# A change to a kernel

A Trainium2 kernel in Tile for eight cores. Each change is traced through the code before it is run; then its result is given, and at the end why.

## The inputs

From the reference program:

~~~python
D_MODEL = 1024
BATCH = 1
SEQ = 256
DEPTH = 2
N_A_LAYERS = DEPTH // 2
N_B_LAYERS = DEPTH - N_A_LAYERS
PLE_DIM = 256
NORM_EPS = 1e-6
GDN_HEADS = 8
GDN_HEAD_DIM = 128
GDN_KEY_DIM = GDN_HEADS * GDN_HEAD_DIM
GDN_VALUE_DIM = GDN_HEADS * GDN_HEAD_DIM
GDN_CONV = 4
GDN_CHUNK = 64
GDN_QKV_DIM = 2 * GDN_KEY_DIM + GDN_VALUE_DIM
GDN_IN_DIM = GDN_QKV_DIM + GDN_VALUE_DIM + 2 * GDN_HEADS
SB_Q_HEADS = 16
SB_KV_HEADS = 4
SB_GROUP = SB_Q_HEADS // SB_KV_HEADS
SB_HEAD_DIM = 64
SB_BLOCK = 128
MOE_GROUPS = 4
MOE_EXPERTS_PER_GROUP = 8
MOE_N_EXPERTS = MOE_GROUPS * MOE_EXPERTS_PER_GROUP
MOE_TOP_K = 2
MOE_D_EXPERT = 256
kernel_name = "yoco_gdn_stickbreak_hmoe"
~~~

The reference program's inputs, by name, type and shape, before any split over the cores:

~~~text
x: bfloat16 [1, 256, 1024]
p: bfloat16 [2, 1, 256, 256]
attn_norm: bfloat16 [2, 1024]
moe_norm: bfloat16 [2, 1024]
ple_norm: bfloat16 [2, 1024]
gdn_w_in: bfloat16 [1, 1024, 4112]
gdn_conv: bfloat16 [1, 4, 3072]
gdn_a_log: bfloat16 [1, 8]
gdn_dt_bias: bfloat16 [1, 8]
gdn_o_norm: bfloat16 [1, 128]
gdn_w_out: bfloat16 [1, 1024, 1024]
kv_norm: bfloat16 [1024]
w_kv: bfloat16 [1024, 512]
sb_w_q: bfloat16 [1, 1024, 1024]
sb_w_out: bfloat16 [1, 1024, 1024]
moe_w_group: bfloat16 [2, 1024, 4]
moe_b_group: bfloat16 [2, 4]
moe_w_expert: bfloat16 [2, 1024, 32]
moe_b_expert: bfloat16 [2, 32]
moe_w_gate: bfloat16 [2, 4, 8, 1024, 256]
moe_w_up: bfloat16 [2, 4, 8, 1024, 256]
moe_w_down: bfloat16 [2, 4, 8, 256, 1024]
ple_w_gate: bfloat16 [2, 1024, 1024]
ple_w_proj: bfloat16 [2, 256, 1024]
final_norm: bfloat16 [1024]
~~~

## The kernel

This version passes the check below. Parts that the changes do not touch are left out, as marked.

~~~python
import math
import concourse.bass as bass
from concourse import mybir
from concourse.masks import make_identity
BF = mybir.dt.bfloat16
HF = mybir.dt.float16
F32 = mybir.dt.float32
I32 = mybir.dt.int32
AF = mybir.ActivationFunctionType
OP = mybir.AluOpType
AX = mybir.AxisListType
ET = mybir.EngineType
# ... lines 13 to 37 left out
def kernel(tc, ins, outs):
    nc = tc.nc
    V, S, G, T, SY = nc.vector, nc.scalar, nc.gpsimd, nc.tensor, nc.sync
    out = outs[0]
    with (
        tc.sbuf_pool(name="w", bufs=1) as W,
        tc.sbuf_pool(name="a", bufs=1) as A,
        tc.psum_pool(name="ps", bufs=6) as PS,
        tc.manual_schedule(),
    ):
# ... lines 48 to 50 left out
        def bank(dt=F32):
            n = 512 if dt == F32 else 1024
            return PS.tile([128, n], dt, name="bank", tag="bank", bufs=6)
# ... lines 54 to 61 left out
        S.dma_start(out=sm1[:], in_=ins["attn_norm"][0].rearrange("(k p) -> k p", p=128))
        w_in = D.tile([128, 4, 8, 128], BF, name="w_in")
        w_ab16 = D.tile([128, 8, 16], BF, name="w_ab16")
        S.dma_start(out=w_ab16[:], in_=wiv[:, :, 4096:4112])
        sc2 = D.tile([128, 2], BF, name="sc2")
        S.dma_start(out=sc2[:, 0:1], in_=ins["gdn_a_log"][0:1, :].broadcast_to([128, 1]))
        S.dma_start(out=sc2[:, 1:2], in_=ins["gdn_dt_bias"][0:1, :].broadcast_to([128, 1]))
# ... lines 69 to 171 left out
        V.tensor_copy(out=idb[:], in_=idf[:])
        idh = A.tile([128, 128], HF, name="idh")
        V.tensor_copy(out=idh[:], in_=idf[:])
# ... lines 175 to 192 left out
        def select(dst, src, cmp, fill, cm, step, base=0):
            G.affine_select(
                out=dst,
# ... lines 196 to 232 left out
        V.tensor_scalar(out=m_lo2[:], in0=m_lo[:], scalar1=NEG, scalar2=None, op0=OP.add)
        def evac(i, out_, in_):
            if i % 2 == 0:
                S.copy(out=out_, in_=in_)
            else:
                V.tensor_copy(out=out_, in_=in_)
        def dummy(n, w=512, dst=None):
            p = bank() if dst is None else dst
            for _ in range(n):
                T.matmul(p[:, 0:w], lhsT=warm[:, 0:128], rhs=warm[:, 0:w], start=True, stop=True)
# ... lines 243 to 252 left out
        dummy(5)
# ... lines 254 to 264 left out
        S.activation(out=junk[:, 1], in_=x_sb[:, 1, :], func=AF.Square, accum_out=ss0[:, 1:2])
        psx = [bank(BF) for _ in range(4)]
        where = {0: (0, 0), 1: (0, 1), 2: (1, 0), 3: (1, 1), 4: (2, 0), 5: (2, 1), 6: (3, 0), 7: (3, 1)}
        ps = bank(BF)
        T.transpose(ps[:, 0:8], sm1[:], idb[0:8, 0:8])
        g0 = D.tile([128, 8], F32, name="g0")
        V.tensor_copy(out=g0[:], in_=ps[:, 0:8])
# ... lines 272 to 280 left out
        def x_out(k):
# ... lines 282 to 285 left out
            else:
                S.activation(out=xT[:, k, :], in_=src, func=AF.Copy, scale=g0[:, k : k + 1])
        for k in (0, 1, 4, 2):
            x_out(k)
        V.tensor_scalar(out=ms0[:], in0=ss0[:], scalar1=1.0 / 1024, scalar2=EPS, op0=OP.mult, op1=OP.add)
# ... lines 291 to 294 left out
        V.tensor_copy(out=scf[:], in_=sc2[:])
        dummy(2)
# ... lines 297 to 322 left out
        ps = bank(BF)
        T.transpose(ps[:, 0:12], smc[:], idb[0:12, 0:12])
# ... lines 325 to 327 left out
        S.activation(out=nea[:], in_=scf[:, 0:1], func=AF.Exp)
        S.copy(out=rrow0[:], in_=prr[:, 0:256])
# ... lines 330 to 332 left out
        V.tensor_tensor(out=u[:, 0, :].unsqueeze(2), in0=pabv[:, :, bass.ds(pid_v, 1)], in1=rc, op=OP.mult)
# ... lines 334 to 341 left out
        V.tensor_scalar(out=u[:, 0, :], in0=u[:, 0, :], scalar1=scf[:, 1:2], scalar2=None, op0=OP.add)
        V.tensor_scalar(out=u[:, 1, :], in0=u[:, 1, :], scalar1=80.0, scalar2=None, op0=OP.min)
        V.tensor_copy(out=gc[:], in_=ps[:, 0:12])
        au = D.tile([128, 2], F32, name="au")
        S.activation(out=au[:], in_=u[:, 0, :], func=AF.Abs)
        S.activation(out=au[:], in_=au[:], func=AF.Exp, scale=-1.0)
        lu = D.tile([128, 2], F32, name="lu")
        S.activation(out=lu[:], in_=au[:], func=AF.Ln, bias=onest[:], scale=1.0)
        S.preload_act_table_set("exp_and_others")
        bi = D.tile([128, 2], F32, name="bi")
        S.activation(out=bi[:], in_=u[:, 1, :], func=AF.Exp)
# ... lines 353 to 364 left out
        def silu_th(p, name):
            th = D.tile([128, 256], F32, name=name + "_th")
            S.activation(out=th[:], in_=p[:, 0:256], func=AF.Tanh, scale=0.5)
# ... lines 368 to 376 left out
        V.scalar_tensor_tensor(out=sp[:], in0=u[:, 0, :], scalar=0.0, in1=lu[:], op0=OP.max, op1=OP.add)
        gst = D.tile([128, 2], F32, name="gst")
        V.tensor_scalar(out=gst[:], in0=sp[:], scalar1=nea[:], scalar2=-1.0, op0=OP.mult, op1=OP.mult)
# ... lines 380 to 388 left out
        dummy(1)
# ... lines 390 to 392 left out
        V.tensor_copy(out=cols[:, 0, :], in_=pg[:, 0:2])
        V.tensor_scalar(out=cols[:, 1, :], in0=pg[:, 0:2], scalar1=-1.0, scalar2=None, op0=OP.mult)
        S.activation(out=ksq[:], in_=k2[:], func=AF.Square)
        V.tensor_scalar(out=bi[:], in0=bi[:], scalar1=-1.0, scalar2=-1.0, op0=OP.mult, op1=OP.add)
        def rowmat(dst, cs, masks):
            if masks is not None:
                T.matmul(dst, lhsT=idh[:], rhs=masks, start=True, stop=False)
            for i, c in enumerate(cs):
                T.matmul(
                    dst[:, i * 128 : i * 128 + 128],
# ... lines 403 to 430 left out
        V.tensor_scalar(out=kn[:], in0=psk[:, 0:2], scalar1=4 * EPS, scalar2=None, op0=OP.add)
        V.reciprocal(out=s2[:], in_=s2[:])
# ... lines 433 to 469 left out
        S.activation(out=e_out[:, 0:128], in_=pe_o[:, 0:128], func=AF.Exp, bias=cols[:, 0, 0:1])
        S.activation(out=e_out[:, 128:384], in_=pe_o[:, 128:384], func=AF.Exp, bias=cols[:, 0, 1:2])
        rs = D.tile([128, 2], F32, name="rs")
        V.scalar_tensor_tensor(out=rs[:], in0=kq[:], scalar=-0.5, in1=s2[:], op0=OP.mult, op1=OP.mult)
# ... lines 474 to 498 left out
        def l_out(dst, i):
            b = int(i > 0)
            V.scalar_tensor_tensor(
                out=dst, in0=pgi[i], scalar=s2[:, b : b + 1], in1=eo[i], op0=OP.mult, op1=OP.mult
# ... lines 503 to 517 left out
        for a in range(2):
            S.activation(
                out=pvr[:, a * 128 : a * 128 + 128],
                in_=pv[:, a * 128 : a * 128 + 128],
                func=AF.Copy,
                scale=rs[:, a : a + 1],
# ... lines 524 to 538 left out
        for b in range(2):
            T.matmul(p1[b][:, 0:128], lhsT=idh[:], rhs=B8[:, b, 1, :], start=True, stop=False)
            T.matmul(p1[b][:, 0:128], lhsT=B8[:, b, 0, :], rhs=B8[:, b, 1, :], start=False, stop=True)
            S.copy(out=TT[:, b], in_=p1[b][:, 0:128])
# ... lines 543 to 548 left out
        py = bank()
# ... lines 550 to 558 left out
        S.copy(out=Y1[:], in_=py[:, 0:384])
# ... lines 560 to 575 left out
        S.activation(out=ea[:, 0:256], in_=pe_a[:, 0:256], func=AF.Exp, bias=cols[:, 1, 0:1])
        S.activation(out=ea[:, 256:384], in_=pe_a[:, 256:384], func=AF.Exp, bias=cols[:, 1, 1:2])
        p1 = [bank() for _ in range(2)]
        py = bank()
# ... lines 580 to 588 left out
        S.copy(out=Y2[:], in_=py[:, 0:384])
        z_half(0)
        r0h = D.tile([128, 2], F32, name="r0h")
        V.tensor_scalar(out=r0h[:], in0=rstd0[:], scalar1=0.5, scalar2=None, op0=OP.mult)
        ms4 = D.tile([128, 2], F32, name="ms4")
        V.tensor_scalar(out=ms4[:], in0=ms0[:], scalar1=4.0, scalar2=None, op0=OP.mult)
# ... lines 595 to 598 left out
        py = bank()
# ... lines 600 to 602 left out
        V.tensor_copy(out=E4[:].rearrange("p b c -> p (b c)"), in_=p1[:, 0:256])
        zth = D.tile([128, 256], F32, name="zth")
        for a in range(2):
            sl = slice(a * 128, a * 128 + 128)
            S.activation(out=zth[:, sl], in_=pz_[:, sl], func=AF.Tanh, scale=r0h[:, a : a + 1])
        apply(py, [E2[:, b, 1] for b in range(2)], Y2)
        S.copy(out=Y3[:], in_=py[:, 0:384])
# ... lines 610 to 613 left out
        S.activation(out=qsq[:], in_=q2[:], func=AF.Square, scale=math.sqrt(128 * EPS))
        at = D.tile([128, 384], HF, name="at")
        V.tensor_tensor(out=at[:], in0=pgq[:, 0:384], in1=ea[:], op=OP.mult)
# ... lines 617 to 619 left out
        py = bank()
        apply(py, [E4[:, b] for b in range(2)], Y3)
        V.tensor_copy(out=X[:], in_=py[:, 0:384])
        V.scalar_tensor_tensor(out=zg[:], in0=zth[:], scalar=1.0, in1=pz_[:, 0:256], op0=OP.add, op1=OP.mult)
# ... lines 624 to 636 left out
        V.tensor_copy(out=MT[:], in_=pm[:, 0:128])
# ... lines 638 to 643 left out
        on = D.tile([128, 256], HF, name="on")
        o_pay = [A.tile([128, 128], HF, name=f"o_pay{a}") for a in range(2)]
        pot = [bank(HF) for _ in range(2)]
        def out_sq(a):
            S.activation(
# ... lines 649 to 651 left out
                scale=math.sqrt(1.0 / 128),
                accum_out=so[:, a : a + 1],
            )
            S.activation(
                out=ro[:, a : a + 1], in_=so[:, a : a + 1], func=AF.Ln, scale=ms4[:, a : a + 1], bias=qe[:, a : a + 1]
            )
            S.activation(out=ro[:, a : a + 1], in_=ro[:, a : a + 1], func=AF.Exp, scale=-0.5)
        onf = D.tile([128, 1], F32, name="onf")
        V.tensor_copy(out=onf[:], in_=onc[:])
        out_sq(0)
        out_sq(1)
        dummy(4)
        for a in range(2):
# ... lines 665 to 669 left out
            if a == 0:
                S.activation(out=o_pay[a][:], in_=pot[a][:, 0:128], func=AF.Copy, scale=onf[:])
# ... lines 672 to 674 left out
        V.tensor_copy(out=x_c[:], in_=x_sb[:, :, bass.ds(pid_v * 128, 128)])
        gd_pool.__exit__(None, None, None)
        late_pool = tc.sbuf_pool(name="late", bufs=1)
        L = late_pool.__enter__()
# ... lines 679 to 684 left out
        def open_link(dsts):
            cm = tc.collective(replica_groups=GROUPS, shared_outs=[whole(d) for d in dsts], sems=len(dsts))
            cc = cm.__enter__()
            link.append((cm, cc))
# ... lines 689 to 692 left out
        def exchange(moves):
            cc = link[0][1]
            incs = []
            for d, s_, kind, pat in moves:
                sem = links[id(d)]
                incs.append(
# ... lines 699 to 706 left out
        def alltoall(dst, src):
            exchange([(dst, src, "rearrange", "R p S f -> S p R f")])
# ... lines 709 to 718 left out
        def share_h(accs, gain, name, kfac, loads, during):
# ... lines 720 to 742 left out
            allgather([m for a in range(2) for m in ((hT[a], pay[a], ROWS), (sT[a], spay[a], SAME))])
            gate((pay[1] if name == "m1" else sq)[0:1, 0:2].bitcast(F32))
            loads()
            hl = A.tile([128, 2, 256], HF, name=name + "hl", tag="hl", bufs=2)
            for a in range(2):
                sl = slice(a * 128, a * 128 + 128)
                S.copy(out=hl[:, 0, sl], in_=accs[a][:, 0:128])
                V.tensor_tensor(out=hl[:, 1, sl], in0=accs[a][:, 0:128], in1=hl[:, 0, sl], op=OP.subtract)
            during(hl)
            r = []
            for a in range(2):
                ss = A.tile([128, 1], F32, name=f"{name}ss{a}", tag=f"sh_ss{a}", bufs=2)
                V.tensor_reduce(out=ss[:], in_=sT[a][:].rearrange("p r t -> p t r"), axis=AX.X, op=OP.add)
                r.append(A.tile([128, 1], F32, name=f"{name}r{a}", tag=f"sh_r{a}", bufs=2))
                G.tensor_tensor(out=r[a][:], in0=ss[:], in1=mhalf[:, 0:1], op=OP.pow)
            return hT, hl, r
        def residual(accs, hl, which=(0, 1)):
            for a in which:
                for i in range(2):
                    T.matmul(
                        accs[a][:, 0:128],
                        lhsT=idh[:],
                        rhs=hl[:, i, a * 128 : a * 128 + 128],
                        start=i == 0,
                        stop=False,
                    )
        esel = A.tile([32, 32, SLOTS], HF, name="esel")
        gk8 = A.tile([128, 8], BF, name="gk8")
        smT = A.tile([128, 4], F32, name="smT")
        slot = A.tile([128, 1], F32, name="slot")
        b_row = A.tile([128, 2, 36], F32, name="b_row")
        w_q2 = W.tile([128, 8, 128], HF, name="w_q2")
        w_k2 = W.tile([128, 8, 2, 64], HF, name="w_k2")
        w_v2 = W.tile([128, 8, 64], HF, name="w_v2")
        def prep():
            ps = bank(BF)
            T.transpose(ps[:, 0:4], sm2[:], idb[0:4, 0:4])
            ps2 = bank()
            T.matmul(
                ps2[:, 0:72], lhsT=ones_b[0:1, :], rhs=b_r[:].rearrange("p l n -> p (l n)"), start=True, stop=True
            )
            V.tensor_copy(out=smT[:], in_=ps[:, 0:4])
            V.tensor_copy(out=b_row[:].rearrange("p l n -> p (l n)"), in_=ps2[:, 0:72])
            merge_router(0)
            S.copy(out=esel[:], in_=idh[0:32, 0:32].unsqueeze(2).broadcast_to([32, 32, SLOTS]))
            V.scalar_tensor_tensor(
                out=u_rank[:], in0=idh[:], scalar=-SHIFT, in1=u_strict[:], op0=OP.mult, op1=OP.add
            )
            V.tensor_scalar(out=gk8[:], in0=gk[:, 0], scalar1=0.125, scalar2=None, op0=OP.mult)
            slot_i = L.tile([128, 1], I32, name="slot_i")
            G.iota(slot_i[:], [[0, 1]], base=0, channel_multiplier=1)
            V.tensor_scalar(out=slot_i[:], in0=slot_i[:], scalar1=SLOTS - 1, scalar2=None, op0=OP.bitwise_and)
            V.tensor_copy(out=slot[:], in_=slot_i[:])
            V.tensor_scalar(out=slot[:], in0=slot[:], scalar1=-SHIFT, scalar2=None, op0=OP.add)
            dummy(6)
        def fold_q():
            G.tensor_tensor(
                out=w_q2[:], in0=w_q[:], in1=gk8[:].unsqueeze(2).broadcast_to([128, 8, 128]), op=OP.mult
            )
        def fold_k():
            for i in range(2):
                G.tensor_tensor(
                    out=w_k2[:, :, i, :],
                    in0=w_kv[:, :, 0, :],
                    in1=gk[:, 1, :].unsqueeze(2).broadcast_to([128, 8, 64]),
                    op=OP.mult,
                )
        def fold_v():
            V.tensor_tensor(
                out=w_v2[:],
                in0=w_kv[:, :, 1, :],
                in1=gk[:, 1, :].unsqueeze(2).broadcast_to([128, 8, 64]),
                op=OP.mult,
            )
        def embed(l):
            ps = bank(BF)
            for kk in range(2):
                for a in range(2):
                    T.transpose(
                        ps[:, kk * 256 + a * 128 : kk * 256 + a * 128 + 128],
# ... lines 823 to 831 stand in the diff
                    T.matmul(
                        pe[:, a * 128 : a * 128 + 128],
                        lhsT=pT[:, kk, a * 128 : a * 128 + 128],
                        rhs=w_pp[l][:, kk, :],
                        start=kk == 0,
                        stop=kk == 1,
                    )
        def moe(acc, l):
# ... lines 840 to 848 stand in the diff
                    load_d(0, (1,))
                    load_ple(0)
                    load_kv(1)
                    load_gu1(10)
                else:
# ... lines 854 to 859 stand in the diff
            gm = tl([128, 2], F32, "gm")
            d = tl([128, 2, 4], F32, "d")
            em = tl([128, 2, 4, 8], F32, "em")
            mx = tl([128, 2, 8], F32, "mx")
            for a in range(2):
                for k in range(8):
                    T.matmul(pr[a][:, 0:36], lhsT=hT[a][:, k, 0:128], rhs=wr[l][:, k, :], start=k == 0, stop=k == 7)
                ps = bank(HF)
                for k in range(8):
                    T.transpose(ps[:, k * 128 : k * 128 + 128], hT[a][:, k, 0:128], idh[:])
                S.activation(
                    out=h_tok[:, a].rearrange("p k d -> p (k d)"), in_=ps[:, 0:1024], func=AF.Copy, scale=rstd[a][:]
                )
            def logits(a):
                V.scalar_tensor_tensor(
                    out=lg[:, a, :],
                    in0=pr[a][:, 0:36],
                    scalar=rstd[a][:],
                    in1=b_row[:, l, :],
                    op0=OP.mult,
                    op1=OP.add,
                )
            def group_max(a):
                V.tensor_reduce(out=gm[:, a : a + 1], in_=lg[:, a, 0:4], axis=AX.X, op=OP.max)
            def group_gap(a):
                V.tensor_scalar(
                    out=d[:, a, :], in0=lg[:, a, 0:4], scalar1=gm[:, a : a + 1], scalar2=None, op0=OP.subtract
                )
            def in_group(a):
                V.scalar_tensor_tensor(
                    out=em[:, a],
                    in0=d[:, a].unsqueeze(2).broadcast_to([128, 4, 8]),
                    scalar=1e30,
                    in1=lg[:, a, 4:36].rearrange("p (g e) -> p g e", e=8),
                    op0=OP.mult,
                    op1=OP.add,
                )
            def top(a):
                V.max(out=mx[:, a, :], in_=em[:, a].rearrange("p g e -> p (g e)"))
            for step, a in (
                (logits, 0),
                (group_max, 0),
                (group_gap, 0),
                (logits, 1),
                (in_group, 0),
                (group_max, 1),
                (top, 0),
                (group_gap, 1),
                (in_group, 1),
# ... lines 909 to 915 stand in the diff
            pp = bank()
            dummy(1)
            T.matmul(pp[:, 0:64], lhsT=u_rank[:], rhs=sel[:].rearrange("p a j -> p (a j)"), start=True, stop=False)
            T.matmul(pp[:, 32:64], lhsT=ones_h[:], rhs=sel[:, 0, :], start=False, stop=True)
            ppt = bank()
            for a in range(2):
                T.matmul(
                    ppt[0:32, a * 128 : a * 128 + 128], lhsT=sel[:, a, :], rhs=u_rank[:], start=True, stop=a == 0
                )
# ... lines 925 to 930 stand in the diff
                out=P[:].rearrange("p (a j) s -> p a j s", a=2),
                in0=pp[:, 0:64]
                .rearrange("p (a j) -> p a j", a=2)[:, :, mine]
                .unsqueeze(3)
                .broadcast_to([128, 2, 4, SLOTS]),
                in1=iota_s[:].rearrange("p (a j) s -> p a j s", a=2),
                op=OP.is_equal,
            )
            OH = [tl([128, 2, 256], HF, f"OH{i}") for i in range(4)]
            def spread(b_, i):
                for r in (2 * i, 2 * i + 1):
                    T.matmul(
                        b_[:, (r % 2) * 256 : (r % 2) * 256 + 256],
                        lhsT=esel[:, 4 * r : 4 * r + 4, :].rearrange("p e s -> p (e s)"),
                        rhs=rank[:],
                        start=True,
                        stop=True,
                    )
            def one_hot(i):
                src = ph[i][:, 0:512] if staged[i] is None else staged[i][:]
                V.tensor_scalar(
                    out=OH[i][:].rearrange("p r t -> p (r t)"), in0=src, scalar1=slot[:], scalar2=None, op0=OP.is_equal
                )
            staged = [None] * 4
            def stage(i):
                staged[i] = tl([128, 512], HF, f"st{i}")
                S.copy(out=staged[i][:], in_=ph[i][:, 0:512])
            pgx = [bank() for _ in range(4)]
            xg = tl([128, 8, 128], HF, "xg")
            if l == 0:
                fold_q()
                fold_k()
            for q in range(4):
                for kk in range(2):
                    k = q * 2 + kk
                    for a in range(2):
                        T.matmul(
                            pgx[q][:, kk * 128 : kk * 128 + 128],
                            lhsT=h_tok[:, a, k, :],
                            rhs=P[:, a * 4 : a * 4 + 4, :].rearrange("p j s -> p (j s)"),
                            start=a == 0,
                            stop=a == 1,
                        )
                evac(q + 1, xg[:, q * 2 : q * 2 + 2, :].rearrange("p k s -> p (k s)"), pgx[q][:, 0:256])
            pc = bank()
            T.matmul(pc[0:1, 0:32], lhsT=ones_h[:, 0:1], rhs=sel[:, 0, :], start=True, stop=False)
            T.matmul(pc[0:1, 0:32], lhsT=ones_h[:, 0:1], rhs=sel[:, 1, :], start=False, stop=True)
            pgu = [bank() for _ in range(2)]
            for f in range(2):
                for k in range(8):
                    for j in range(4):
                        T.matmul(
                            pgu[f][32 * j : 32 * j + 32, 0:256],
                            lhsT=xg[:, k, 32 * j : 32 * j + 32],
                            rhs=w_gu[l][:, j, k, :, f * 128 : f * 128 + 128],
                            start=k == 0,
                            stop=k == 7,
                            tile_position=(0, 32 * j),
                        )
            dl = tl([128, 2, 5], F32, "dl")
            V.tensor_tensor(
                out=dl[:, :, 0:4], in0=emf[:, :, mine], in1=mx[:, :, 0:1].broadcast_to([128, 2, 4]), op=OP.subtract
            )
            V.tensor_tensor(out=dl[:, :, 4:5], in0=mx[:, :, 1:2], in1=mx[:, :, 0:1], op=OP.subtract)
            ed = tl([128, 2, 5], F32, "ed")
            S.activation(out=ed[:], in_=dl[:], func=AF.Exp)
            eg = tl([128, 2, 4], F32, "eg")
            S.activation(out=eg[:], in_=d[:], func=AF.Exp)
            cnt = tl([1, 1], F32, "cnt")
            V.tensor_reduce(out=cnt[:], in_=pc[0:1, 0:32], axis=AX.X, op=OP.max)
            cnti = tl([1, 1], I32, "cnti")
            V.tensor_copy(out=cnti[:], in_=cnt[:])
            gs = tl([128, 2], F32, "gs")
            V.tensor_reduce(out=gs[:], in_=eg[:], axis=AX.X, op=OP.add)
            wf = tl([128, 2], F32, "wf")
            V.scalar_tensor_tensor(out=wf[:], in0=ed[:, :, 4], scalar=1.0, in1=gs[:], op0=OP.add, op1=OP.mult)
            V.reciprocal(out=wf[:], in_=wf[:])
            wl = tl([128, 2, 4], F32, "wl")
            V.scalar_tensor_tensor(
                out=wl[:], in0=ed[:, :, 0:4], scalar=0.5, in1=sel[:, :, mine], op0=OP.mult, op1=OP.mult
            )
            wh = tl([128, 2, 4], HF, "wh")
            V.tensor_tensor(out=wh[:], in0=wl[:], in1=wf[:].unsqueeze(2).broadcast_to([128, 2, 4]), op=OP.mult)
            th = tl([128, 2, 128], F32, "th")
            hh = tl([128, 2, 128], HF, "hh")
            hhT = tl([128, 2, 128], HF, "hhT")
            ws = tl([128, 1], F32, "ws")
            pws = bank()
            pst = [bank(HF) for _ in range(2)]
            for f in range(2):
                S.activation(out=th[:, f], in_=pgu[f][:, 0:128], func=AF.Tanh, scale=0.5)
                V.scalar_tensor_tensor(
                    out=th[:, f], in0=th[:, f], scalar=1.0, in1=pgu[f][:, 0:128], op0=OP.add, op1=OP.mult
                )
                if f == 1:
                    for j in range(4):
                        for a in range(2):
                            T.matmul(
                                pws[32 * j : 32 * j + 32, 0:1],
                                lhsT=P[:, a * 4 + j, :],
                                rhs=wh[:, a, j : j + 1],
                                start=a == 0,
# ... lines 1033 to 1039 stand in the diff
            ph = accs_bank()
            for i in range(2):
                spread(ph[i], i)
            T.transpose(pst[1][:, 0:128], hh[:, 1], idh[:])
            S.copy(out=ws[:], in_=pws[:, 0:1])
            stage(0)
            stage(1)
            V.tensor_copy(out=hhT[:, 1], in_=pst[1][:, 0:128])
            yg = [tl([128, 8, 64], HF, f"yg{i}") for i in range(2)]
            py = [bank() for _ in range(4)]
            for f in range(2):
                for q in range(4):
                    h, g = divmod(q, 2)
                    for j in range(4):
                        T.matmul(
                            py[q][32 * j : 32 * j + 32, 0:256].rearrange("p (s c) -> p s c", c=64),
                            lhsT=hhT[:, f, 32 * j : 32 * j + 32],
                            rhs=w_d[l][:, j, f].rearrange("p (s c) -> p s c", c=128)[
                                :, 4 * g : 4 * g + 4, 64 * h : 64 * h + 64
                            ],
                            start=f == 0,
                            stop=f == 1,
                            tile_position=(0, 32 * j),
# ... lines 1063 to 1072 stand in the diff
                iota_r = tl([128, 8, SLOTS], F32, "iota_r")
                V.tensor_copy(out=iota_r[:], in_=iota_s[:])
                slot_r = tl([128, 1], F32, "slot_r")
                V.tensor_copy(out=slot_r[:], in_=slot[:])
                nri = tl([1, 1], I32, "nri")
                V.tensor_scalar(out=nri[:], in0=cnti[:], scalar1=SLOTS - 1, scalar2=None, op0=OP.add)
                V.tensor_scalar(out=nri[:], in0=nri[:], scalar1=5, scalar2=None, op0=OP.arith_shift_right)
                pos = tl([128, 64], F32, "pos")
                pf = acc_bank()
                T.matmul(pf[:, 0:64], lhsT=u_rank[:], rhs=sel[:].rearrange("p a j -> p (a j)"), start=True, stop=False)
                T.matmul(pf[:, 32:64], lhsT=ones_h[:], rhs=sel[:, 0, :], start=False, stop=True)
                V.tensor_copy(out=pos[:], in_=pf[:, 0:64])
                Pr = tl([128, 8, SLOTS], HF, "Pr")
                xr = tl([128, 8, 128], HF, "xr")
                tr = tl([128, 2, 128], F32, "tr")
                hr = tl([128, 2, 128], HF, "hr")
                hrT = tl([128, 2, 128], HF, "hrT")
                wsr = tl([128, 1], F32, "wsr")
                yr = tl([128, 8, 128], HF, "yr")
                YR_ = tl([128, 8, 128], HF, "YR_")
                OHr = tl([128, 8, 256], HF, "OHr")
                nr = nc.values_load(nri[0:1, 0:1], min_val=1, max_val=8)
                with tc.For_i(1, nr, 1):
                    V.tensor_scalar(out=iota_r[:], in0=iota_r[:], scalar1=float(SLOTS), scalar2=None, op0=OP.add)
                    V.tensor_scalar(out=slot_r[:], in0=slot_r[:], scalar1=float(SLOTS), scalar2=None, op0=OP.add)
                    V.tensor_tensor(
                        out=Pr[:].rearrange("p (a j) s -> p a j s", a=2),
                        in0=pos[:]
                        .rearrange("p (a j) -> p a j", a=2)[:, :, mine]
                        .unsqueeze(3)
                        .broadcast_to([128, 2, 4, SLOTS]),
                        in1=iota_r[:].rearrange("p (a j) s -> p a j s", a=2),
                        op=OP.is_equal,
                    )
                    for q in range(4):
                        pf = acc_bank()
                        for kk in range(2):
                            k = q * 2 + kk
                            for a in range(2):
                                T.matmul(
                                    pf[:, kk * 128 : kk * 128 + 128],
                                    lhsT=h_tok[:, a, k, :],
                                    rhs=Pr[:, a * 4 : a * 4 + 4, :].rearrange("p j s -> p (j s)"),
                                    start=a == 0,
                                    stop=a == 1,
                                )
                        evac(q, xr[:, q * 2 : q * 2 + 2, :].rearrange("p k s -> p (k s)"), pf[:, 0:256])
                    for f in range(2):
                        pf = acc_bank()
                        for k in range(8):
                            for j in range(4):
                                T.matmul(
                                    pf[32 * j : 32 * j + 32, 0:256],
                                    lhsT=xr[:, k, 32 * j : 32 * j + 32],
                                    rhs=w_gu[l][:, j, k, :, f * 128 : f * 128 + 128],
                                    start=k == 0,
                                    stop=k == 7,
                                    tile_position=(0, 32 * j),
                                )
                        S.activation(out=tr[:, f], in_=pf[:, 0:128], func=AF.Tanh, scale=0.5)
                        V.scalar_tensor_tensor(
                            out=tr[:, f], in0=tr[:, f], scalar=1.0, in1=pf[:, 0:128], op0=OP.add, op1=OP.mult
                        )
                        V.tensor_tensor(out=hr[:, f], in0=pf[:, 128:256], in1=tr[:, f], op=OP.mult)
                    pf = acc_bank()
                    for f in range(2):
                        T.matmul(pf[:, f * 128 : f * 128 + 128], lhsT=hr[:, f], rhs=idh[:], start=True, stop=True)
                    V.tensor_copy(out=hrT[:].rearrange("p f s -> p (f s)"), in_=pf[:, 0:256])
                    pf = acc_bank()
                    for j in range(4):
                        for a in range(2):
                            T.matmul(
                                pf[32 * j : 32 * j + 32, 0:1],
                                lhsT=Pr[:, a * 4 + j, :],
                                rhs=wh[:, a, j : j + 1],
                                start=a == 0,
                                stop=a == 1,
                                tile_position=(0, 32 * j),
                            )
                    V.tensor_copy(out=wsr[:], in_=pf[:, 0:1])
                    for q in range(4):
                        pf = acc_bank()
                        for f in range(2):
                            for j in range(4):
                                T.matmul(
                                    pf[32 * j : 32 * j + 32, 0:256],
                                    lhsT=hrT[:, f, 32 * j : 32 * j + 32],
                                    rhs=w_d[l][:, j, f, q * 256 : q * 256 + 256],
                                    start=f == 0,
                                    stop=f == 1,
                                    tile_position=(0, 32 * j),
                                )
                        V.tensor_scalar(
                            out=yr[:, q * 2 : q * 2 + 2, :].rearrange("p k d -> p (k d)"),
                            in0=pf[:, 0:256],
                            scalar1=wsr[:],
                            scalar2=None,
                            op0=OP.mult,
                        )
                    open_link([YR_])
                    alltoall(YR_, yr)
                    close_link()
                    for i in range(4):
                        pf = acc_bank()
                        spread(pf, i)
                        V.tensor_scalar(
                            out=OHr[:, 2 * i : 2 * i + 2, :].rearrange("p r t -> p (r t)"),
                            in0=pf[:, 0:512],
                            scalar1=slot_r[:],
                            scalar2=None,
                            op0=OP.is_equal,
                        )
                    pa = accs_bank()
                    residual(pa, hl)
                    for a in range(2):
                        for r in range(8):
                            T.matmul(
                                pa[a][:, 0:128],
                                lhsT=YR_[:, r, :],
                                rhs=OHr[:, r, a * 128 : a * 128 + 128],
                                start=False,
                                stop=r == 7,
                            )
                    for a in range(2):
# ... lines 1197 to 1204 stand in the diff
            YAh = [YA[:, :, 0:64], YA[:, :, 64:128]]
            open_link(YAh + (share_bufs("p0", "at") + o2_all + share_bufs("m1") if l == 0 else share_bufs("p1") + f_all + f_sT))
            for q in range(4):
                h, g = divmod(q, 2)
                dst = yg[h][:, 4 * g : 4 * g + 4, :].rearrange("p s c -> p (s c)")
                if q % 2 == 0:
                    S.activation(out=dst, in_=py[q][:, 0:256], func=AF.Copy, scale=ws[:])
                else:
# ... lines 1213 to 1220 stand in the diff
                load_gu1(4)
            else:
                load_ple(1)
                SY.dma_start(out=fn_b[:], in_=ins["final_norm"].rearrange("(o n) -> o n", o=1).broadcast_to([128, 128]))
            for i in range(4):
                one_hot(i)
            for a in range(2):
                for r in range(8):
                    T.matmul(
                        acc2[a][:, 0:128],
                        lhsT=YA[:, r, :],
                        rhs=OH[r // 2][:, r % 2, a * 128 : a * 128 + 128],
                        start=False,
                        stop=r == 7,
                    )
            return acc2, e
        o2_all = [L.tile([128, 8, 128], HF, name=f"o2_all{a}") for a in range(2)]
        f_all = [L.tile([128, 8, 128], HF, name=f"f_all{a}") for a in range(2)]
        f_sT = [L.tile([128, 8, 1], F32, name=f"f_sT{a}") for a in range(2)]
        open_link(o_all + share_bufs("m0"))
        allgather([(o_all[a], o_pay[a], ROWS) for a in range(2)])
        gate(o_pay[0][0:1, 0:2].bitcast(F32))
        SY.dma_start(out=w_q[:], in_=rows(ins["sb_w_q"][0]))
        load_kv(0)
        load_router(1)
        prep()
        acc = accs_bank()
        for a in range(2):
            T.matmul(acc[a][:, 0:128], lhsT=x_c[:, a, :], rhs=idb[:], start=True, stop=False)
        for a in range(2):
            for k in range(8):
                T.matmul(acc[a][:, 0:128], lhsT=w_go[:, k, :], rhs=o_all[a][:, k, :], start=False, stop=k == 7)
            dummy(1, 128)
        acc, e = moe(acc, 0)
        def ple_gate(acc, l, e, middle):
            nm_ = f"p{l}"
            def loads():
                if l == 0:
                    SY.dma_start(out=w_so[:], in_=rows(ins["sb_w_out"][0]))
                    load_gu1(9)
            hT, hl, rh = share_h(acc, smT[:, 2 + l : 3 + l], nm_, 4.0, loads, lambda hl: dummy(2))
            th = L.tile([128, 256], HF, name=nm_ + "th", tag="pth")
            m = L.tile([128, 256], HF, name=nm_ + "m", tag="pm")
            pg_ = [bank() for _ in range(2)]
            def z_th(a):
                for k in range(8):
                    T.matmul(
                        pg_[a][:, 0:128], lhsT=hT[a][:, k, 0:128], rhs=w_pg[l][:, k, :], start=k == 0, stop=k == 7
                    )
                sl = slice(a * 128, a * 128 + 128)
                S.activation(out=th[:, sl], in_=pg_[a][:, 0:128], func=AF.Tanh, scale=rh[a][:])
            def half(a):
                sl = slice(a * 128, a * 128 + 128)
                V.tensor_tensor(out=m[:, sl], in0=th[:, sl], in1=e[:, sl], op=OP.mult)
            z_th(0)
            middle(hl)
            z_th(1)
            return m, hl, half
        nxt = []
        def ple0_middle(hl):
            nxt.append(accs_bank())
            residual(nxt[0], hl)
            for a in range(2):
                T.matmul(nxt[0][a][:, 0:128], lhsT=e[:, a * 128 : a * 128 + 128], rhs=idh[:], start=False, stop=False)
            fold_v()
        m, hl, half = ple_gate(acc, 0, e, ple0_middle)
        acc = nxt.pop()
        for a in range(2):
            half(a)
            if a == 1:
                dummy(1)
            T.matmul(acc[a][:, 0:128], lhsT=m[:, a * 128 : a * 128 + 128], rhs=idh[:], start=False, stop=True)
        def at_during(hl):
            S.preload_act_table_set("natural_log_exp_and_others")
            merge_router(1)
            for i in range(2):
                T.matmul(pz[i][:, 0:384], lhsT=idh[:], rhs=m3_up[:], start=True, stop=False)
            dummy(2)
        def at_loads():
            load_gu1(36)
# ... lines 1301 to 1305 left out
        rr = L.tile([128, 256], F32, name="rr")
        kq_ = L.tile([128, 2, 256], HF, name="kqT")
        kT, qT = kq_[:, 0], kq_[:, 1]
        vt = L.tile([128, 2, 64], HF, name="vt")
# ... lines 1310 to 1313 left out
        def drain(a):
            sl = slice(a * 128, a * 128 + 128)
            S.copy(out=rr[:, sl], in_=prr[a][:, 0:128])
# ... lines 1317 to 1343 left out
        for a in range(2):
            S.activation(out=vt[:, a, :], in_=pv_[:, a * 64 : a * 64 + 64], func=AF.Copy, scale=rstd[a][:])
# ... lines 1346 to 1349 left out
        for i in range(2):
            ph = hp[i]
            T.matmul(pz[i][:, 0:256], lhsT=kT[ph, 0:128], rhs=qT[ph, :], start=False, stop=False)
            T.matmul(pz[i][:, 256:384], lhsT=kT[ph, 128:256], rhs=qT[ph, 128:256], start=False, stop=True)
        for i in range(2):
            ph = hp[i]
            T.matmul(pr_[0][i][:, 0:128], lhsT=kT[ph, 0:128], rhs=qT[ph, 0:128], start=False, stop=False)
        for i in range(2):
            ph = hp[i]
            d_ = pr_[1][i]
            T.matmul(d_[:, 0:256], lhsT=idh[:], rhs=m3_up[:, 128:384], start=True, stop=False)
            T.matmul(d_[:, 0:128], lhsT=kT[ph, 0:128], rhs=qT[ph, 128:256], start=False, stop=False)
            T.matmul(d_[:, 128:256], lhsT=kT[ph, 128:256], rhs=qT[ph, 128:256], start=False, stop=False)
        po_ = accs_bank()
        dummy(4, dst=po_[1])
        zc = [L.tile([128, 256], F32, name=f"zc{i}") for i in range(3)]
        spz = [L.tile([128, 256], HF, name=f"spz{i}") for i in range(3)]
        atn = [L.tile([128, 256], HF, name=f"atn{i}") for i in range(3)]
        o2_pay = [L.tile([128, 128], HF, name=f"o2_pay{a}") for a in range(2)]
# ... lines 1369 to 1372 left out
        def clip(u_):
            for i, src, dst in parts[u_]:
                V.tensor_scalar(out=zc[u_][:, dst], in0=pz[i][:, src], scalar1=60.0, scalar2=None, op0=OP.min)
        def expz(u_):
            S.activation(out=zc[u_][:], in_=zc[u_][:], func=AF.Exp)
        def log1p(u_):
            S.activation(out=zc[u_][:], in_=zc[u_][:], func=AF.Ln, bias=1.0, scale=1.0)
        def logits_of(u_):
            for i, src, dst in parts[u_]:
                V.tensor_tensor(out=spz[u_][:, dst], in0=pz[i][:, src], in1=zc[u_][:, dst], op=OP.max)
                p = pr_[int(u_ > 0)][i]
                n = 256 if u_ else 128
                T.matmul(p[:, 0:n], lhsT=nl_incl[:], rhs=spz[u_][:, dst], start=False, stop=u_ == 0)
                if u_:
                    T.matmul(p[:, 0:128], lhsT=negones_h[:], rhs=spz[u_][:, 128:256], start=False, stop=True)
        def weights(u_):
            for i, src, dst in parts[u_]:
                n = 256 if u_ else 128
                S.activation(out=atn[u_][:, dst], in_=pr_[int(u_ > 0)][i][:, 0:n], func=AF.Exp)
# ... lines 1392 to 1411 left out
        V.tensor_copy(out=o2_pay[0][:], in_=po_[0][:, 0:128])
# ... lines 1413 to 1423 left out
        V.tensor_copy(out=o2_pay[1][:], in_=po_[1][:, 0:128])
        allgather([(o2_all[a], o2_pay[a], ROWS) for a in range(2)])
        acc = accs_bank()
        dummy(1)
        for a in range(2):
            residual(acc, hl, (a,))
            if a == 0:
                dummy(1)
            for k in range(8):
                T.matmul(acc[a][:, 0:128], lhsT=w_so[:, k, :], rhs=o2_all[a][:, k, :], start=False, stop=k == 7)
            if a == 0:
                dummy(3)
        acc, e = moe(acc, 1)
        uu = L.tile([128, 256], F32, name="uu")
        pt = []
        def ple1_middle(hl):
            pt.append(bank())
# ... lines 1441 to 1446 left out
        h6 = L.tile([128, 256], F32, name="h6")
        f_pay = [L.tile([128, 128], HF, name=f"f_pay{a}") for a in range(2)]
        f_sp = [L.tile([128, 1], F32, name=f"f_sp{a}") for a in range(2)]
        sqf = L.tile([128, 256], BF, name="sqf")
        ssp = L.tile([128, 2], F32, name="ssp")
# ... lines 1452 to 1482 left out
        rf = L.tile([128, 2], F32, name="rf")
        fo = [L.tile([128, 8, 128], BF, name=f"fo{a}") for a in range(2)]
        def f_scale(a):
# ... lines 1486 to 1489 left out
            else:
                S.activation(out=r_, in_=r_, func=AF.Ln)
                S.activation(out=r_, in_=r_, func=AF.Exp, scale=-0.5)
        def f_write(a, lo, hi, on_act):
            src = f_all[a][:, lo:hi, :]
            dst = fo[a][:, lo:hi, :]
            r_ = rf[:, a : a + 1]
            if on_act:
                S.activation(out=dst, in_=src, func=AF.Copy, scale=r_)
            else:
                V.tensor_scalar(out=dst, in0=src, scalar1=r_, scalar2=None, op0=OP.mult)
            (S if on_act else SY).dma_start(
                out=out[0, a * 128 : a * 128 + 128, lo * 128 : hi * 128], in_=dst.rearrange("p r d -> p (r d)")
# ... lines 1503 to 1510 left out
~~~

## The check

Each version is built for the chip and then run in the instruction-level simulator with its race detector on. The run must end, and the outputs must be finite and agree with the reference within bounds. A version can fail by a data race, a semaphore race, a deadlock, NaN or inf, wrong values, a read of memory that it has not written, or a refusal by the build. The simulator fills memory that was never written with NaN and refuses most reads of bytes that still belong to an earlier tile. Tile gives a tile its slot at its first write; tiles of one tag take their slots in the order in which the code first writes them, while other ready work may be reordered; a deadlock over slots is found when the kernel is built. The race detector takes semaphore waits and drains, with what follows from them, as order. Queue order serves between TensorE's matmuls and transposes, except in the row-tile case below; on another engine it does not order a compute instruction's write after an earlier compute instruction's read, whatever the distance. It also counts as data races, when nothing orders them, two engines on one PSUM bank and 32-partition quadrant, reads included; two matmuls from different row tiles of one tiling mode into one bank and quadrant; and two Pool instructions in which different Q7 cores both read or both write the same 16 partitions, the cores being counted from each operand's start partition. A wait on an engine's compute instruction covers its earlier compute instructions. Most reads of SBUF or PSUM bytes last written under another tensor's name are refused, padding included.

## Change 1, to the kernel above

~~~diff
--- before.py
+++ after.py
@@ -823,9 +823,7 @@
                         p_sb[:, l, a, kk * 128 : kk * 128 + 128],
                         idb[:],
                     )
-            pT = L.tile([128, 2, 256], HF, name=f"pT{l}", tag="pT")
-            S.copy(out=pT[:].rearrange("p k t -> p (k t)"), in_=ps[:, 0:512])
-            return pT
+            return ps
         def embed_out(pT, l, pe):
             for a in range(2):
                 for kk in range(2):
@@ -840,9 +838,11 @@
             nm_ = f"m{l}"
             def tl(shape, dt, n, bufs=1):
                 return L.tile(shape, dt, name=nm_ + n, tag="mp_" + n, bufs=bufs)
+            pps = []
             def during(hl):
                 S.preload_act_table_set("exp_and_others")
-                dummy(4)
+                pps.append(embed(l))
+                dummy(3)
             def loads():
                 if l == 0:
                     load_d(0, (0,))
@@ -854,6 +854,8 @@
                     load_gu1(64 - gu1_next[0])
                     load_d(1, (0, 1))
             hT, hl, rstd = share_h(acc, smT[:, l : l + 1], nm_, 1.0, loads, during)
+            pT = L.tile([128, 2, 256], HF, name=f"pT{l}", tag="pT")
+            V.tensor_copy(out=pT[:].rearrange("p k t -> p (k t)"), in_=pps[0][:, 0:512])
             pr = [bank() for _ in range(2)]
             h_tok = tl([128, 2, 8, 128], HF, "tok")
             lg = tl([128, 2, 36], F32, "lg")
@@ -909,7 +911,9 @@
                 (top, 1),
             ):
                 step(a)
-            dummy(3)
+            pe = bank()
+            embed_out(pT, l, pe)
+            dummy(2)
             emf = em[:].rearrange("p a g e -> p a (g e)")
             sel = tl([128, 2, 32], HF, "sel")
             V.tensor_tensor(out=sel[:], in0=emf, in1=mx[:, :, 1:2].broadcast_to([128, 2, 32]), op=OP.is_ge)
@@ -925,6 +929,8 @@
             T.matmul(ppt[0:32, 128:256], lhsT=sel[:, 0, :], rhs=ones_h[:], start=False, stop=True)
             rank = tl([32, 256], HF, "rank")
             S.copy(out=rank[:], in_=ppt[0:32, 0:256])
+            e = L.tile([128, 256], HF, name=f"emb{l}", tag="emb")
+            S.activation(out=e[:], in_=pe[:, 0:256], func=AF.Copy, scale=0.5)
             mine = bass.ds(pid_v * 4, 4)
             P = tl([128, 8, SLOTS], HF, "P")
             V.tensor_tensor(
@@ -1033,7 +1039,6 @@
                                 stop=a == 1,
                                 tile_position=(0, 32 * j),
                             )
-                    pT = embed(l)
                     T.transpose(pst[0][:, 0:128], hh[:, 0], idh[:])
                     V.tensor_copy(out=hhT[:, 0], in_=pst[0][:, 0:128])
                 V.tensor_tensor(out=hh[:, f], in0=pgu[f][:, 128:256], in1=th[:, f], op=OP.mult)
@@ -1063,10 +1068,10 @@
                         )
             ph.append(bank())
             spread(ph[2], 2)
-            pe = bank()
+            ph.append(bank())
             if l == 0:
-                dummy(2, dst=pe)
-            embed_out(pT, l, pe)
+                dummy(2, dst=ph[3])
+            spread(ph[3], 3)
             cv = nc.values_load(cnti[0:1, 0:1], min_val=0, max_val=256)
             close_link()
             with tc.If(cv > SLOTS):
@@ -1197,8 +1202,6 @@
                         sl = slice(a * 128, a * 128 + 128)
                         V.tensor_copy(out=hl[:, 0, sl], in_=pa[a][:, 0:128])
                         V.tensor_tensor(out=hl[:, 1, sl], in0=pa[a][:, 0:128], in1=hl[:, 0, sl], op=OP.subtract)
-            ph.append(bank())
-            spread(ph[3], 3)
             acc2 = accs_bank()
             residual(acc2, hl)
             YA = tl([128, 8, 128], HF, "YA")
@@ -1213,8 +1216,6 @@
                     V.tensor_scalar(out=dst, in0=py[q][:, 0:256], scalar1=ws[:], scalar2=None, op0=OP.mult)
                     alltoall(YAh[h], yg[h])
             stage(2)
-            e = L.tile([128, 256], HF, name=f"emb{l}", tag="emb")
-            S.activation(out=e[:], in_=pe[:, 0:256], func=AF.Copy, scale=0.5)
             gate(yg[0][0:1, 7, 62:64].bitcast(F32))
             if l == 0:
                 load_p(1)
~~~

### Trace

1. The hunks in order.
 - `embed` now returns the PSUM tile `ps` (BF bank, tag "bank"); the `pT` tile and its Scalar copy leave it.
 - `during` in `moe` gains `pps.append(embed(l))`, and `dummy(4)` becomes `dummy(3)`: one more "bank" tile.
 - After `share_h`, `pT` (tag "pT", [128,2,256] HF) is written by `V.tensor_copy` from `pps[0][:, 0:512]`.
 - After the routing steps, `pe = bank()` and `embed_out` are added; `dummy(3)` becomes `dummy(2)`.
 - After `rank`, `e` (tag "emb") is written by Scalar from `pe`.
 - `embed` leaves the `f == 1` block.
 - After `spread(ph[2], 2)`, the sixth bank becomes `ph[3]`, and its spread moves before the `If`.
 - The old `ph[3]` spread and the old `e` write go away.

2. Names and shapes. Is every name bound before use? `pps` is made before `during` is defined, and `share_h` calls `during(hl)` before it returns, so `pps[0]` exists. `embed_out(pT, l, pe)` keeps its arguments. `return acc2, e` finds `e`. `pT` flattened is 512 columns, `pps[0][:, 0:512]` is 512, and the transposes fill columns 0, 128, 256 and 384, each 128 wide. Every column read is written.

3. Operand legality. The new Vector copy reads bf16 from PSUM and writes fp16 to SBUF. The Trainium skill's PSUM page allows Vector reads of any dtype at element alignment; the narrow-write trap concerns writes into PSUM, and this write goes to SBUF. There is one tensor input from PSUM. The `e` activation keeps its operands. Legal.

4. Are the inputs of `embed` and `embed_out` loaded before the earlier position? `embed(l)` reads `p_sb[:, l]` and `idb`; `embed_out` reads `w_pp[l]`. The bodies of `load_p` and `load_ple` are left out. The question is then whether any load call in the code stands between the new and old positions.
 - For l=0, `share_h` runs `loads()` (`load_d`, `load_ple(0)`, `load_kv(1)`, `load_gu1(10)`) before `during(hl)`. From there to the old `embed` and `embed_out` places no load call is printed; `load_p(1)` and `load_gu1(4)` come after the `If`.
 - For l=1, `load_p(1)` was issued at the end of `moe(acc, 0)`, and `load_gu1` and `load_d(1, ...)` again precede `during`. The late `load_ple(1)` follows both the old and new `embed_out`, so the move does not cross it.
 No writer is crossed, so each read has the same preceding writers in code order, with Tile's waits on them.

5. Banks, first stretch. Can six slots of "bank" be held up? Call the embed tile E. In `during` E is written, then a dummy tile. After `during`, `share_h` opens no bank. Next on TensorE come `pr[0]`, a transpose bank, `pr[1]` and another transpose bank.
 - E, dummy, pr0, h0, pr1, h1 make six, with the dummy ended at its last matmul.
 - E's last read is the Vector copy right after `share_h`. That copy needs only E, and on Vector it stands behind reductions that wait for the exchange, not for a later TensorE instruction.
 - `pe` is the next first write and can take the dummy's slot or E's. Then come the `dummy(2)` and `dummy(1)` tiles, `pp` and `ppt`.
 - h0 and h1 are released by Scalar's `h_tok`, pr0 and pr1 by `logits`. None of those needs `pe`.
 The lines of `share_h` from 720 to 742 are left out; any bank of theirs shown as read later would have to be used after `during`, and the printed tail has none.

6. Does the `e` read stall Scalar in a cycle? Scalar's order is `rank` from `ppt`, then `e` from `pe`. TensorE's order is `embed_out`, dummies, `pp`, `ppt`. Both producers are earlier on TensorE than anything waiting for `e`. `embed_out` waits for `pT` on Vector, which precedes the routing steps. `pp` needs `sel` on Vector, also behind nothing of `pe`. No cycle.

7. Middle stretch. `pp` ends at `P`, `ppt` at `rank`, `pe` at `e`. Then `pgx[0..3]` are each evacuated in turn, then `pc`, `pgu[0]`, `pgu[1]`, `pws`, `pst[0]`, `pst[1]`. That last group is six at most, and the removed `embed` tile was an extra one here, so pressure falls. The removed block took away only a Scalar copy into `pT`; its consumer `embed_out` moved with it, so no wait is left without its producer.

8. Last stretch. `py[0..3]`, `ph[2]`, `ph[3]`: exactly six live across the `If`, since `py` and `ph[2]`, `ph[3]` are read after it. Is a seventh wanted before they drain? The `If` body prints only `acc_bank()` and `accs_bank()`; `acc2` is `accs_bank()` too, and `one_hot`, `residual` and the `acc2` matmuls open no "bank". The old code held `pe` in this place and asked for a seventh after the `If`; now nothing does.
 For `ph[3]` to start, `pws` must be released by `S.copy(out=ws...)` and `pst[1]` by the `hhT` copy, both issued before `py`. Six fit.

9. Contents of `ph[3]`. For l=0 `dummy(2, dst=ph[3])` writes columns 0 to 511, then `spread(ph[3], 3)` runs r=6 and 7 with `start=True, stop=True` into 0:256 and 256:512. Does a dummy value survive? Each column is overwritten; the second `start` clears bits, not data, and neither half accumulates afterwards. `one_hot(3)` sees `staged[3]` as None and reads `ph[3][:, 0:512]`. `rank` and `esel` are not rewritten between the old and new spread places, the `If` included. Values match.

10. Row tiles in that bank. Dummy uses `warm` while spread contracts over the 32 rows of `esel`. Is this a pair of different row tiles of one tiling mode? Both spreads start on partition 0, hence one row tile. The rows of `warm` are left out; a full-height dummy would be another mode, and a one-quadrant spread shares row position 0 with it. The rule on different row tiles of one mode is not met on what is printed.

11. `pe` accumulation. In `embed_out` the loop is a outside, kk inside: a=0 kk=0 start, kk=1 stop, then a=1. The second start clears `has_written` over the bank, as the Trainium skill's PSUM page says, but group a=0 is complete and its data stays. `pe` has its bank to itself, so the dummies and `pp` cannot clear or collide there.

12. Tags of one slot. `pT1` is written by Vector after `pT0`'s matmuls, and `emb1` by Scalar after `emb0`'s readers: `ple0_middle` matmuls and `half`. Those stand wholly before `moe(acc, 1)`, and the writes stay after them. For l=1 `e` is read in code after `moe` returns. The earlier write thus overtakes no reader. Space: no new SBUF tag or size.

13. Neighbouring accesses. The `If` branch rewrites `hl` and accumulators, not `e`, `pT` or `ph[3]`. `YA`, `alltoall`, `open_link` and `close_link` keep their relative order, so no semaphore count changes.

14. Weighing. No fault is found. The riskiest new access is `spread(ph[3], 3)` as sixth bank before the `If`; it is closed by `acc2 = accs_bank()` and the absence of any further `bank()` before `one_hot`. Next is the early read of `p_sb`, closed by `loads()` preceding `during(hl)`. What remains open is left-out helper code. The forecast is a pass.

Verdict before the run: it passes the check (chance of passing: 89 in 100).

### Result

The version passed the check.

## Why change 1 passed

A near version deadlocked:

~~~text
concourse.bass_interp.DeadlockException: Deadlock detected!
Tile bank_1078 (needed by I-1079, InstMatmult from kernel.py::242) is waiting for a slot of tag 'bank' (without tag= or offset=, a tile's tag is its name) of pool 'ps' (bufs=6); all of that tag's slots are held by bank_1036, bank_1037, bank_1038, bank_1039, bank_1072, bank_1075.
If the tiles on a line above must be live at the same time, raise bufs= for their tag or give some of them another tag.
Core 0, ins I-1080, InstMatmult from kernel.py::242 deadlocked waiting for instruction I-1079, InstMatmult from kernel.py::242 to start in instruction I-1080
[cut]
~~~

From that version to this one:

~~~diff
--- before.py
+++ after.py
@@ -1070,7 +1070,7 @@
             spread(ph[2], 2)
             ph.append(bank())
+            if l == 0:
+                dummy(2, dst=ph[3])
             spread(ph[3], 3)
-            if l == 0:
-                dummy(2)
             cv = nc.values_load(cnti[0:1, 0:1], min_val=0, max_val=256)
             close_link()
~~~

The tag "bank" has six slots, and across the `If` all six are live: `py[0]` to `py[3]`, `ph[2]` and `ph[3]`. The four `py` tiles are read only after the `If`, by the `yg` writes; `ph[2]` waits for `stage(2)` and `ph[3]` for `one_hot(3)`, also after it. A seventh first write at this point on TensorE cannot get a slot. The line that avoids it is `dummy(2, dst=ph[3])`: with `dst` given, `p = bank() if dst is None else dst` takes no new tile. Its matmuls land in the bank that `spread(ph[3], 3)` then overwrites column by column with `start=True`.

The near version called `dummy(2)` without `dst`, after `spread(ph[3], 3)`, so it opened its own bank. The message fits: `bank_1078`, first needed by a matmul of the dummy line, waits while six tiles hold every slot. The four consecutive ones, `bank_1036` to `bank_1039`, are likely `py`, and `bank_1072` and `bank_1075` likely `ph[2]` and `ph[3]`; the message does not name them so. Every read that would free one of those six is on Scalar or Vector and stands after the `If`, while the dummy stands before it. The kernel before the change also opened a seventh, its `ph[3]`, ahead of those reads, but after the `If`, and it passed. The rule, from the message and the code: tiles of one tag that are live together may not exceed `bufs=6`.

On a chip. No chip run of this version is shown, and a pass in the simulator leaves that open.

The trace in hindsight. Step 8 decided it: it counted six live tiles and found no further `bank()`; the near version's message confirms that a seventh before the `If` is fatal. Step 9 closed the reuse of `ph[3]` by the dummy. The run settles the doubts in steps 4 and 5 on left-out loads and `share_h` lines, and step 10's on the unseen rows of `warm`; those three steps rested partly on such lines. Step 12 says the readers of `emb0` "stand wholly before `moe(acc, 1)`" and names matmuls and `half`, which holds. Step 5's "None of those needs `pe`" also holds: `h_tok` and `logits` read `pr`, the transpose banks, `rstd` and `b_row`. Step 7 understates one thing: the removed `embed` call took away its four transposes too, not "only a Scalar copy"; nothing turns on it.

To carry over. When a change moves PSUM tiles of one tag so that they stay live across a conditional, count the live tiles there against `bufs`, and check every filler matmul helper for whether it opens a tile of its own or writes into one already held.
